# A change to a kernel

A Trainium2 kernel in raw Bass. Each change is traced through the code before it is run; then its result is given, and at the end why.

## The inputs

From the reference program:

~~~python
D_MODEL = 2048
BATCH = 1
SEQ = 512
DEPTH = 1
DEC_BATCH = 8
DEC_SEQ = 8
PAST_LEN = 2048
PAGE_SIZE = 128
ATT_WIDTH = D_MODEL // 2
SSM_WIDTH = D_MODEL - ATT_WIDTH
HEAD_DIM = 128
N_ATT_HEADS = ATT_WIDTH // HEAD_DIM
SSM_GROUP = 16
N_SSM_GROUPS = SSM_WIDTH // SSM_GROUP
SSM_STATE = 64
D_FF = 4 * D_MODEL
Q_BLOCK = 128
ALPHA = (2 * DEPTH) ** 0.25
BETA = (8 * DEPTH) ** -0.25
LN_EPS = 1e-5
N_MOD = 6
IN_COLS = 3 * ATT_WIDTH + N_ATT_HEADS + SSM_WIDTH
SCALE = HEAD_DIM ** -0.5
FORGET_BIAS_LO = 2.0
FORGET_BIAS_HI = 10.0
kernel_name = "fox_s5_parallel_heads_deepnorm_adaln_step"
~~~

The reference program's inputs, by name, type and shape:

~~~text
x_prompt: float32 [1, 512, 2048]
x_sample: float32 [8, 8, 2048]
c_prompt: float32 [1, 2048]
c_sample: float32 [8, 2048]
cache_k: float32 [1, 160, 128, 8, 128]
cache_v: float32 [1, 160, 128, 8, 128]
cache_logf: float32 [1, 160, 128, 8]
state_ssm_re: float32 [1, 8, 64, 64]
state_ssm_im: float32 [1, 8, 64, 64]
page_table: int32 [8, 16]
w_ada: float32 [1, 2048, 12288]
b_ada: float32 [1, 12288]
w_in: float32 [1, 2048, 4104]
b_f: float32 [1, 8]
w_o: float32 [1, 2048, 2048]
a_re: float32 [1, 64, 64]
a_im: float32 [1, 64, 64]
log_dt: float32 [1, 64]
b_re: float32 [1, 64, 64, 16]
b_im: float32 [1, 64, 64, 16]
c_re: float32 [1, 64, 16, 64]
c_im: float32 [1, 64, 16, 64]
d_skip: float32 [1, 64, 16]
w_glu: float32 [1, 64, 16, 32]
b_glu: float32 [1, 64, 32]
ln1_g: float32 [1, 2048]
ln1_b: float32 [1, 2048]
w_up: float32 [1, 2048, 8192]
w_down: float32 [1, 8192, 2048]
ln2_g: float32 [1, 2048]
ln2_b: float32 [1, 2048]
~~~

## The kernel

This version passes the check below. Parts that the changes do not touch are left out, as marked.

~~~python
import math
from contextlib import ExitStack
import concourse.bass as bass
from concourse import mybir
ALU = mybir.AluOpType
ACT = mybir.ActivationFunctionType
AX = mybir.AxisListType
F32 = mybir.dt.float32
F32R = mybir.dt.float32r
I32 = mybir.dt.int32
P = 128
D = 2048
KC = D // P
SEQ = 512
NB = 8
NQ = 8
NS = NB * NQ
NT = SEQ // P
TILES = NT + 1
H = 8
DH = 128
AW = H * DH
# ... lines 23 to 25 left out
G = 64
GC = 16
# ... lines 28 to 31 left out
GP = G // 2
# ... lines 33 to 36 left out
SCALE = DH ** -0.5
# ... lines 38 to 45 left out
NR = 3
NW = 3
GK = 2
CW = 512
# ... lines 50 to 61 left out
def program(nc, a, o):
    with ExitStack() as ctx:
        base = 16512
        end = 229368
        def at(name, shape, off, dt=F32):
            n = 4
            for s in shape[1:]:
                n *= s
            assert base + off + n <= end, (name, base + off + n, end)
            return nc.alloc_sbuf_tensor_at(name, shape, dt, offset=base + off)
# ... lines 72 to 92 left out
        def S(name):
            if name in REUSED:
                name = REUSED[name][0]
            if name not in sems:
                sems[name] = ctx.enter_context(nc.semaphore(name))
            return sems[name]
# ... lines 99 to 106 left out
        W0 = 20224
        ident = const("ident", [P, P])
# ... lines 109 to 113 left out
        ones = const("ones", [1, P])
# ... lines 115 to 120 left out
        logf = const("logf", [H, SEQ + NS])
# ... lines 122 to 129 left out
        SL = GK * CW * 4
# ... lines 131 to 134 left out
        X0 = W0 + (NR + 2 * NW + 3) * SL
# ... lines 136 to 139 left out
        ps = [ctx.enter_context(nc.psum_tensor(f"ps{i}", [P, 512], F32)) for i in range(8)]
# ... lines 141 to 160 left out
        qTs = at("qTs", [P, H, NS], R0 + 61440)
        kTs = at("kTs", [P, H, NS], R0 + 63488)
# ... lines 163 to 172 left out
        PJ = [("k", AW, 0), ("k", AW + CW, 1), ("q", 0, 0), ("q", CW, 1),
              ("v", 2 * AW, 0), ("v", 2 * AW + CW, 1), ("u", 3 * AW + H, 0), ("u", 3 * AW + H + CW, 1)]
        NGC = KC // GK
# ... lines 176 to 191 left out
        def split_act(e, g, gl, first, hid):
            e.wait_ge(*raw_count(g))
            if not first:
                e.wait_ge(S("w_used"), g - NW + 1)
            nc.scalar.activation(whi[gl % NW][:, :, :], rawt(g)[:, :, :], ACT.Copy).then_inc(S("w_hi"), 1)
        def split_dve(e, g, gl):
            e.wait_ge(S("w_hi"), g + 1)
            nc.vector.tensor_tensor(wlo[gl % NW][:, :, :], rawt(g)[:, :, :],
                                    whi[gl % NW][:, :, :].bitcast(F32), ALU.subtract).then_inc(S("w_lo"), 1)
# ... lines 201 to 204 left out
        def pe_chunk(e, c, g0, gl0, kinds, nk, hi, lo, sm, free, after=None, need=None, close=True, end=None,
                     tiles=range(TILES), where=bank):
            for gi in range(nk // GK if end is None else end):
                e.wait_ge(S("w_lo"), g0 + gi + 1)
                hw, lw = whi[(gl0 + gi) % NW], wlo[(gl0 + gi) % NW]
                for k2 in range(GK):
                    k = gi * GK + k2
                    for t in tiles:
# ... lines 213 to 231 left out
                        if t == tiles[-1] and k2 == GK - 1:
                            mm.then_inc(S("w_used"), 1)
# ... lines 234 to 237 left out
        def norm_dve(e, own, name, src, t, wait, rnd=0, dst=None, st=None):
# ... lines 239 to 252 left out
            dst = src[0:r, :] if dst is None else dst
# ... lines 254 to 286 left out
        def turn_keep(e, t):
            for i, (tt, q) in enumerate(GROUPS):
# ... lines 289 to 291 left out
                if t < NT:
                    dst, src = xv[:, 4 * q:4 * q + 4, t * P:t * P + P], ps[4 + i % 2][:, :].rearrange(
                        "p (k n) -> p k n", k=4)
                else:
                    dst, src = xsv[:, 8 * q:8 * q + 8, :], ps[4 + i % 2][:, :].rearrange("p (k n) -> p k n", k=8)
                nc.scalar.activation(dst, src, ACT.Copy).then_inc(S("a_val"), 1)
        def modulate(e, own, j):
# ... lines 299 to 312 left out
            for k in (4 * j + 1, 4 * j + 3):
                e.wait_ge(S("m_hi"), k + j + 1)
                nc.vector.tensor_tensor(xlo[:, k, :], xv[:, k, :], xhi[:, k, :].bitcast(F32),
                                        ALU.subtract).then_inc(S("m_low"), 1)
            e.wait_ge(S("m_hi"), 5 * j + 5)
            nc.vector.tensor_tensor(xsm[:, ks, NS:2 * NS], xsv[:, ks, :], xsm[:, ks, 0:NS].bitcast(F32),
                                    ALU.subtract).then_inc(S("m_low"), 1)
# ... lines 320 to 326 left out
        def modulate_low(e, k):
            e.wait_ge(S("m_hi"), k + k // 4 + 1)
            nc.gpsimd.tensor_tensor(xlo[:, k, :], xv[:, k, :], xhi[:, k, :].bitcast(F32),
                                    ALU.subtract).then_inc(S("m_lo"), 1)
# ... lines 331 to 367 left out
        def turn_pool(e, name, i):
            e.wait_ge(S(name + "_hi"), i + 1)
            nc.gpsimd.tensor_tensor(turn_dst(i, 1), turn_src(i), turn_dst(i, 0).bitcast(F32),
                                    ALU.subtract).then_inc(S(name + "_lo"), 1)
# ... lines 372 to 398 left out
        def gate_dma(e, ev):
# ... lines 400 to 404 left out
            cols = slice(q * CW, q * CW + CW)
            e.wait_ge(S("gate_row"), i + 1)
            e.dma_start(gate_d[i // 4, :, cols], gstage[:, i % 2, :]).then_inc(S(f"gate_out{i % 2}"), 16)
        def gate_prompt(half, cs):
            return gate_d[half, 0:1, cs].to_broadcast([P, cs.stop - cs.start])
        def gate_sample(half, cs):
            return gate_d[half, 1:1 + NB, cs].unsqueeze(1).to_broadcast([NB, NQ, cs.stop - cs.start])
        def ada_evac(e, own, ev):
            kind, m = ev
            i = gate_index(m)
            if kind == "turn":
# ... lines 416 to 420 left out
                nc.vector.tensor_tensor(m4, m4, badaT[:, x:x + 4].unsqueeze(2).to_broadcast([P, 4, 9]),
# ... lines 422 to 427 left out
        def ada_event_pe(e, ev):
            kind, m = ev
            i = gate_index(m)
            if kind == "turn":
# ... lines 432 to 436 left out
                for b in range(4):
                    mm = nc.tensor.transpose(ps[7][:, b * P:b * P + P], gpart[m % 2][:, b * P:b * P + P], ident[:, :])
# ... lines 439 to 441 left out
            for b in range(4):
                mm = nc.tensor.transpose(ps[7][0:1 + NB, b * P:b * P + P], modT[:, 4 * ORD[m] + b, :], ident[:, :])
# ... lines 444 to 461 left out
                ada_event_pe(e, ev)
        tok = at("tok", [64, 3, AW], X0)
        usb = at("usb", [P, 8, NQ, NB], X0 + 12288)
        lfo = at("lfo", [P, TILES, H], X0 + 14336)
# ... lines 466 to 472 stand in the diff
        psum_ = at("psum_", [P, 4 * H], X0 + 61568)
        prc = at("prc", [P, 4 * H], X0 + 61696)
        NGT = len(PJ) * NGC
        def p_sp(e):
            e.wait_ge(S("w_used"), NGT)
            e.wait_ge(S("fcum"), 1)
            for r in (0, 32):
                e.dma_start(nraw[r:r + H, :], nfc[:, 0:SEQ]).then_inc(S("bf_in"), 16)
            ada_ready(e)
            e.wait_ge(S("csum_out0"), 64)
            e.wait_ge(S("csum_out1"), 64)
            e.wait_ge(S("w_used"), NGT)
            for i, src in enumerate([qs_d, o["k_sample"][0].rearrange("b q h d -> (b q) (h d)"), us_d]):
                e.dma_start(tok[:, i, :], src).then_inc(S("tok_in"), 16)
            e.wait_ge(S("ust_out"), 128)
            for i, n in enumerate(["a_re", "a_im"]):
                e.dma_start(prmr[:, i, :], a[n][0].rearrange("(gp r) n -> gp (r n)", r=2)).then_inc(S("prm_in"), 16)
            e.dma_start(ldi[:, :], a["log_dt"]).then_inc(S("prm_in"), 16)
            e.dma_start(d32i[:, :], a["d_skip"][0].rearrange("(gp r) c -> gp (r c)", r=2)).then_inc(S("prm_in"), 16)
            for i in range(2):
                e.dma_start(bgi[:, i, :, :], a["b_glu"][0][:, i * GC:(i + 1) * GC].rearrange(
                    "(k r) e -> k r e", k=8)).then_inc(S("prm_in"), 16)
            for i, n in enumerate(["c_re", "c_im"]):
# ... lines 496 to 500 left out
            for i, n in enumerate(["b_re", "b_im"]):
                e.dma_start(bt[:, i, :, :], a[n][0].rearrange("(gp r) n c -> (r n) gp c", r=2)).then_inc(
                    S("bt_in"), 16)
            e.wait_ge(S("tok_ev"), 2)
            e.wait_ge(S("usb_out"), 128)
            e.wait_ge(S("lf_out"), 32)
            e.wait_ge(S("k_out0"), 32)
            e.wait_ge(S("k_out1"), 32)
            for s in range(T):
                e.dma_start(U[s * GC:s * GC + GC, :, :], u_d.rearrange("(g c) s j -> s c g j", c=GC)[s]).then_inc(
# ... lines 511 to 532 stand in the diff
            e.wait_ge(S("lfo"), 1)
            e.dma_start(o["logf_prompt"][0, 0].rearrange("(t p) h -> p t h", p=P), lfo[:, 0:NT, :]).then_inc(
                S("lf_out"), 16)
            e.dma_start(o["logf_sample"][0].rearrange("b q h -> (b q) h"), lfo[0:NS, NT, :]).then_inc(S("lf_out"), 16)
            for t in range(NT):
                e.wait_ge(S("kout"), 2 * t + 2)
                e.dma_start(o["k_prompt"][0, 0, t * P:t * P + P].rearrange("s h d -> s (h d)"),
                            kout[t][:, :]).then_inc(S(f"k_out{t % 2}"), 16)
# ... lines 541 to 546 left out
            sh = [P, GP, GC]
            kr, ki = (prm[:, i, :].unsqueeze(2).to_broadcast(sh) for i in (12, 13))
            for (dst, x1, x2, op) in ((0, 0, 1, ALU.subtract), (1, 1, 0, ALU.add)):
                own(nc.gpsimd.tensor_tensor(bb[:, dst], kr, bt[:, x1], ALU.mult))
                own(nc.gpsimd.tensor_tensor(bbt[:, :, :], ki, bt[:, x2], ALU.mult))
                ins = nc.gpsimd.tensor_tensor(bb[:, dst], bb[:, dst], bbt[:, :, :], op)
                if dst == 0:
# ... lines 554 to 557 left out
            e.wait_ge(S("cc"), 2)
            for i in range(2):
                done = ("Y_re", "Y_im")[i]
                for k in range(2):
                    gs = slice(GH * k, GH * k + GH)
                    sh = [P, GH, T, GC]
                    pr, pi = (P9[:, 1:, x, gs].rearrange("p t g -> p g t").unsqueeze(3).to_broadcast(sh)
                              for x in (0, 1))
                    cr, ci = (cc[:, x, gs, :].unsqueeze(2).to_broadcast(sh) for x in (0, 1))
                    y = Y[i][:, gs, 1:, :]
                    nc.gpsimd.tensor_tensor(y, (cr, ci)[i], pr, ALU.mult)
                    own(nc.gpsimd.tensor_tensor(ytmp[:, :, :, :], (ci, cr)[i], pi, ALU.mult))
# ... lines 570 to 600 stand in the diff
                for b in range(4):
# ... lines 602 to 612 stand in the diff
                    if h >= 1:
                        e.wait_ge(S("p_exp"), 4 * (h - 1) + i + 1)
                    nc.tensor.matmul(ps[i][:, 0:w], hsel[:, h, :], nhl[:, 0:w], start=True, stop=True)
                    nc.tensor.matmul(ps[i][:, 0:w], qT[:, h, i * P:i * P + P], kT[:, h, 0:w], start=False, stop=True,
                                     skip_group_check=True).then_inc(S("p_s"), 1)
            def turn(h):
                for i in range(NT):
# ... lines 620 to 622 left out
                        e.wait_ge(S("p_T"), n - 1)
                    for k in range(i + 1):
                        mm = nc.tensor.transpose(ps[4 + i % 2][:, k * P:k * P + P], pb[h % 2][:, i, k * P:k * P + P],
                                                 ident[:, :])
# ... lines 627 to 649 stand in the diff
                        mm.then_inc(S("c_T"), 1)
# ... lines 651 to 671 stand in the diff
                    e.wait_ge(S("p_s"), n + 1)
                    d = ps[i][:, i * P:i * P + P]
                    own(nc.vector.tensor_tensor(d, d, diag[:, :], ALU.add))
                    nc.vector.tensor_reduce(pmx[:, n:n + 1], ps[i][:, 0:(i + 1) * P], AX.X, ALU.max,
                                            negate=True).then_inc(S("p_mx"), 1)
            def inverses(h):
                for n in range(4 * h, 4 * h + NT):
                    e.wait_ge(S("p_exp"), n + 1)
# ... lines 680 to 688 stand in the diff
                    prm_angle(e, own)
                if h == 1:
                    prm_gain(e, own)
# ... lines 692 to 702 stand in the diff
                for i in tiles:
                    n = 4 * h + i
                    e.wait_ge(S("p_mx"), n + 1)
                    w = (i + 1) * P
# ... lines 707 to 719 left out
                                         ps[4 + i % 2][:, 0:(i + 1) * P].rearrange("p (k n) -> p k n", n=P),
                                         ACT.Copy).then_inc(S("p_T"), 1)
            exps(0, range(NT))
            shares(0)
# ... lines 724 to 736 stand in the diff
                        nc.scalar.activation(Y[i][:, :, 0, :], cT, ACT.Copy, scale=(1.0, -1.0)[i])
                        nc.scalar.activation(cc[:, i], cT, ACT.Copy, scale=(1.0, -1.0)[i]).then_inc(S("cc"), 1)
                if h == H - 1:
                    e.wait_ge(S("powers"), 1)
# ... lines 741 to 743 left out
                nc.scalar.activation(qT[:, h, :], ps[6 + h % 2][:, :], ACT.Copy).then_inc(S("p_o"), 1)
        kpad_d = scratch("kpad_d", (G, GC, 15 * GC))
        zs_d = scratch("zs_d", (AW, T, NJ))
        GH = GP // 2
        NX = GP // 2
        Y = [at(f"Y{i}", [P, GP, T + 1, GC], W0 + 18432 * i) for i in range(2)]
        Sj = at("Sj", [P, NJ, 2, GP], W0 + 36864)
        ytmp = at("ytmp", [P, GH, T, GC], W0 + 36864)
        bbt = at("bbt", [P, GP, GC], W0 + 119296)
        dd = at("dd", [32, GP, 32], W0 + 115200)
        expi = at("expi", [P, GP], R0 + 61056, I32)
        expw = at("expw", [P, 3, GP], R0 + 60672)
        Z = at("Z", [P, G, NJ], W0 + 36864)
        Hd = at("Hd", [P, 2, GP, NJ], W0 + 92160)
        craw = at("craw", [P, 2, 4, P], W0 + 36864)
        Kst = at("Kst", [32, GP, T * GC], W0 + 92160)
        Kbd = at("Kbd", [P, 2, GP, 32], W0 + 75776)
# ... lines 761 to 768 left out
        Hst = at("Hst", [P, NCH + 1, 2, GP], R0 + 16384)
        bb = at("bb", [P, 2, GP, GC], W0 + 111104)
        bt = at("bt", [P, 2, GP, GC], W0 + 40960)
        cc = at("cc", [P, 2, GP, GC], W0 + 115200)
        Mb = [at(f"Mb{i}", [P, 8, P], R0 + 33280 + 4096 * i) for i in range(3)]
        P9 = at("P9", [P, T + 1, 2, GP], R0 + 49664)
        PR = at("PR", [P, 2, GP, T], R0 + 56064)
        hs = at("hs", [P, 2, NB, GP], R0 + 47616)
        prm = at("prm", [P, 16, GP], R0 + 51968)
        rt = at("rt", [P, 2, 2, GP], R0 + 54016)
        prmr = at("prmr", [GP, 2, P], R0 + 54528)
        h0 = at("h0", [P, 2, NB, GP], R0 + 45568)
        bgi = at("bgi", [8, 2, 8, GC], R0 + 58112)
        bgT = at("bgT", [P, 2, 8], R0 + 59392)
        d32 = at("d32", [32, GP], R0 + 59776)
        d32i = at("d32i", [GP, 32], R0 + 59904)
        ldi = at("ldi", [1, G], R0 + 60032)
        eye16 = at("eye16", [32, GC], R0 + 60288)
        dT = at("dT", [32, GC], R0 + 60352)
        L16 = at("L16", [P, 2, GP], R0 + 60416)
# ... lines 789 to 795 stand in the diff
        assert pos[0] + 4096 <= W0
        adx = [at(f"adx{i}", [P, GK, CW], W0 + 73728 + 4096 * i) for i in range(4)]
        selj = at("selj", [P, 32], FIN0)
        GW = 2 * NGP
# ... lines 800 to 846 left out
        def p_done(e):
            e.wait_ge(S("p_o"), H)
            e.wait_ge(S("tok_ev"), 2)
# ... lines 850 to 853 left out
            e.wait_ge(S("ust_out"), 128)
            e.wait_ge(S("v_out"), 64)
        def s_sp(e):
# ... lines 857 to 859 left out
            for i, n in enumerate(["state_ssm_re", "state_ssm_im"]):
                for k in range(2):
                    e.dma_start(h0r[:, i, k, :], a[n][0, 4 * k:4 * k + 4].rearrange(
                        "b (gp r) n -> (b gp) (r n)", r=2)).then_inc(S("prm_in"), 16)
# ... lines 864 to 912 left out
            for i, n in enumerate(["ssm_re", "ssm_im"]):
# ... lines 914 to 916 left out
                e.dma_start(o[n + "_prompt"][0, 0].rearrange("(gp r) n -> gp (r n)", r=2),
                            hout[0:GP, i, 2, :]).then_inc(S("st_out"), 16)
# ... lines 919 to 928 left out
        def s_pe(e):
# ... lines 930 to 963 left out
            e.wait_ge(S("prm_in"), 160)
# ... lines 965 to 967 left out
            mm.then_inc(S("prm_T"), 1)
# ... lines 969 to 997 left out
            def states():
                e.wait_ge(S("hs"), 1)
                for i in range(2):
                    for k in range(2):
                        nc.tensor.transpose(ps[0][:, (2 * i + k) * P:(2 * i + k + 1) * P],
                                            hs[:, i, 4 * k:4 * k + 4, :].rearrange("p b g -> p (b g)"), ident[:, :])
                    mm = nc.tensor.transpose(ps[1][0:GP, i * P:i * P + P], Hst[:, NCH, i, :], ident[:, :])
# ... lines 1005 to 1007 left out
            def outputs(b):
# ... lines 1009 to 1011 left out
                for q in range(4):
# ... lines 1013 to 1017 left out
                    for i in range(2):
                        for r in range(2):
                            rp = slice(r * 64, r * 64 + 64)
# ... lines 1021 to 1072 left out
        def x_part(e, own, b):
            gs = slice(2 * b, 2 * b + 2)
            sh = [P, 2, T, GC]
            side = b < XP
            tab = ps[3][:, :].rearrange("p (i g t) -> p i g t", i=2, g=GP) if side else PR
            pr, pi = (tab[:, k, gs, :].unsqueeze(3).to_broadcast(sh) for k in (0, 1))
            mid = [ps[2][:, i * 256:i * 256 + 256].rearrange("p (q t c) -> p q t c", q=2, t=T) if side else
                   (xtmp, xtmp2)[i][:, :, :, :] for i in (0, 1)]
            br, bi = (bb[:, k, gs, :].unsqueeze(2).to_broadcast(sh) for k in (0, 1))
# ... lines 1082 to 1090 left out
            nc.vector.tensor_tensor(xr_, xr_, mid[0], ALU.subtract).then_inc(S("X_re"), 1)
# ... lines 1092 to 1105 left out
            own(V.tensor_scalar(expi[:, :], n, 2.0 ** 23, 127.0 * 2.0 ** 23, ALU.mult, ALU.add))
            own(V.scalar_tensor_tensor(out, q, 1.0, expi[:, :].bitcast(F32), ALU.add, ALU.mult))
        (LDT, ARE, AIM, ARD, ANG, MAG, RED, K0, SIN, COS, DEN, NR_, KRE, KIM, T1, T2) = (
            prm[:, i, :] for i in range(16))
        LR, LI = P9[:, 1, 0, :], P9[:, 1, 1, :]
# ... lines 1111 to 1122 stand in the diff
            own(V.tensor_tensor(ARD, ARE, LDT, ALU.mult))
            own(V.tensor_tensor(ANG, AIM, LDT, ALU.mult))
            exp_to(own, MAG, ARD)
        def prm_angle(e, own):
# ... lines 1127 to 1142 left out
        def prm_gain(e, own):
            own(V.tensor_tensor(DEN, ARE, ARE, ALU.mult))
            own(V.tensor_tensor(T2, AIM, AIM, ALU.mult))
# ... lines 1146 to 1152 left out
            own(V.tensor_tensor(KRE, NR_, ARE, ALU.mult))
            own(V.tensor_tensor(T2, LI, AIM, ALU.mult))
            own(V.tensor_tensor(KRE, KRE, T2, ALU.add))
            own(V.tensor_tensor(KRE, KRE, DEN, ALU.mult))
            own(V.tensor_tensor(KIM, LI, ARE, ALU.mult))
            own(V.tensor_tensor(T2, NR_, AIM, ALU.mult))
            own(V.tensor_tensor(KIM, KIM, T2, ALU.subtract))
            V.tensor_tensor(KIM, KIM, DEN, ALU.mult).then_inc(S("gain"), 1)
            e.wait_ge(S("gain"), 1)
        def prm_powers(e, own):
            for k in range(2, T + 1):
                sh = [P, 2, GP]
                V.tensor_tensor(rt[:, 0], P9[:, k - 1], LR.unsqueeze(1).to_broadcast(sh), ALU.mult)
                own(V.tensor_tensor(rt[:, 1], P9[:, k - 1], LI.unsqueeze(1).to_broadcast(sh), ALU.mult))
                V.tensor_tensor(P9[:, k, 0], rt[:, 0, 0], rt[:, 1, 1], ALU.subtract)
# ... lines 1168 to 1171 left out
        def s_dve(e):
            own = owns["dve"]
            V = nc.vector
            V.tensor_reduce(selj[:, :], ident[:, :].rearrange("p (j i) -> p i j", j=4), AX.X, ALU.add).then_inc(
# ... lines 1176 to 1190 left out
            e.wait_ge(S("eye16"), 1)
            dsh = [32, GP, 32]
            V.tensor_tensor(dd[:, :, :], ident[0:32, 0:32].unsqueeze(1).to_broadcast(dsh),
                            d32[:, :].unsqueeze(2).to_broadcast(dsh), ALU.mult).then_inc(S("s_prm"), 1)
            e.wait_ge(S("prm_T"), 2)
            nc.vector.tensor_copy(h0[:, :, :, :].rearrange("p i b g -> p (i b g)"), ps[2][:, :]).then_inc(
                S("prm_ev"), 1)
            e.wait_ge(S("prm_ev"), 2)
            e.wait_ge(S("S_ev"), NX)
            own(V.memset(Hst[:, 0, :, :], 0.0))
            sh = [P, 2, GP]
            l8r, l8i = (P9[:, T, i, :].unsqueeze(1).to_broadcast(sh) for i in (0, 1))
            V.tensor_tensor(rt[:, 0], P9[:, T], l8r, ALU.mult)
            own(V.tensor_tensor(rt[:, 1], P9[:, T], l8i, ALU.mult))
            V.tensor_tensor(L16[:, 0], rt[:, 0, 0], rt[:, 1, 1], ALU.subtract)
# ... lines 1206 to 1208 left out
            full = [P, HC, GP]
            f8r, f8i = (P9[:, T, i, :].unsqueeze(1).to_broadcast(full) for i in (0, 1))
# ... lines 1211 to 1218 left out
            V.tensor_tensor(od[:, :, 0], od[:, :, 0], tmp[:, :, 0], ALU.subtract)
            own(V.tensor_tensor(od[:, :, 1], od[:, :, 1], tmp[:, :, 1], ALU.add))
            l16r, l16i = (L16[:, i].unsqueeze(1).to_broadcast(sh) for i in (0, 1))
            for j in range(0, NCH, 2):
# ... lines 1223 to 1225 left out
                V.tensor_tensor(Hst[:, j + 2, 0], rt[:, 0, 0], rt[:, 1, 1], ALU.subtract)
# ... lines 1227 to 1254 left out
            V.tensor_copy(hout[0:GP, :, 2, :], ps[1][0:GP, 0:2 * P].rearrange("p (i n) -> p i n", i=2)).then_inc(
# ... lines 1256 to 1263 left out
            V.tensor_tensor(pre[:, :, :], offs[:, :].unsqueeze(2).to_broadcast([P, H, PAGE]), pre[:, :, :],
                            ALU.subtract).then_inc(S("D"), 1)
# ... lines 1266 to 1273 left out
        def s_act(e):
# ... lines 1275 to 1312 left out
            def sigmoids(q):
                if q == 0:
                    e.wait_ge(S("h_out"), 3)
                for n in range(4 * q, 4 * q + 4):
# ... lines 1317 to 1319 left out
                    nc.scalar.activation(z, ps[6 * (n % 2) + 1][:, 0:GLN], ACT.Sigmoid,
                                         bias=bgT[:, 1, k:k + 1]).then_inc(S("sig"), 1)
# ... lines 1322 to 1332 left out
        RING = 12
        KTB = [0, 1, 5, 6]
        PTB = [7, 5]
        KG = PAST // 512
# ... lines 1337 to 1362 left out
        def page_list():
            keys = lambda i: [("cache_k", i // KG, i % KG * 4 + k, ("kturn_d", H * i + H)) for k in range(4)]
# ... lines 1365 to 1371 left out
        def cache_pages(e, ns):
            loads = page_list()
            e.wait_ge(S("pages_in"), 16)
            for n in ns:
# ... lines 1376 to 1379 left out
                if k < PAGES:
                    c = b * PAGES + k
                    r = e.value_load(pages[0:1, c:c + 1], min_val=0, max_val=NPOOL - 1)
                    dst, src = pg[n % RING][:, :], a[cache][0][bass.ds(r, 1)].rearrange("o p h d -> (o p) (h d)")
                else:
                    dst, src = pg[n % RING][0:NQ, :], o["v_sample"][0, b].rearrange("q h d -> q (h d)")
                e.dma_start(dst, src).then_inc(S(f"page{n % RING}"), 16)
# ... lines 1387 to 1416 left out
        def bias(e, b):
# ... lines 1418 to 1430 left out
            lo = slice(32, 32 + H)
            nc.gpsimd.tensor_tensor(dhl[lo, :], draw[lo, :], dhl[lo, :].bitcast(F32), ALU.subtract).then_inc(
                S("d_lo"), 1)
        def d_pe(e):
# ... lines 1435 to 1479 left out
            def values(b, xs):
# ... lines 1481 to 1487 left out
                def turn_p(k):
# ... lines 1489 to 1492 left out
                    nc.tensor.transpose(ps[PTB[m % 2]][0:rows, 0:P], sc[b % 2][:, k * P:k * P + rows],
                                        ident[:, :]).then_inc(S("pt_t"), 1)
# ... lines 1495 to 1711 left out
        def f_sp(e):
# ... lines 1713 to 1718 left out
            for i, t in enumerate(FT):
                dst = (o["y_prompt"][0, t * P:t * P + P] if t < NT else o["y_sample"].rearrange("b q d -> (b q) d"))
                for half in range(2):
                    cs = slice(half * (D // 2), (half + 1) * (D // 2))
                    e.wait_ge(S("y_row"), B("y_row") + 2 * i + half + 1)
                    e.dma_start(dst[:, cs], yt[0:tile_rows(t), t, cs]).then_inc(S("out"), 16)
            e.wait_ge(S("out"), 32 * TILES)
        def stream(e, split, chunks, evac, after=None):
# ... lines 1727 to 1739 left out
        def last_high(e, x):
            e.wait_ge(*raw_count(FG + x))
            e.wait_ge(S("w_used"), FUSED[x])
            nc.scalar.activation(FHI[x][:, :, :], raw[(FG + x) % NR][:, :, :], ACT.Copy).then_inc(S("w_hi"), 1)
        def last_low(e, x):
            e.wait_ge(S("w_hi"), FG + FS.index(x) + 1)
            nc.vector.tensor_tensor(FLO[x][:, :, :], raw[(FG + x) % NR][:, :, :], FHI[x][:, :, :].bitcast(F32),
                                    ALU.subtract).then_inc(S("w_lo"), 1)
# ... lines 1748 to 1751 left out
        def f_pool(e):
# ... lines 1753 to 1774 left out
            e.dma_start(brow[1][:, :], a["ln1_b"][:, D // 2:].to_broadcast([P, D // 2])).then_inc(S("gb_in"), 16)
            e.dma_start(grow[:, :], a["ln1_g"].to_broadcast([P, D])).then_inc(S("gb_in"), 16)
            e.dma_start(brow[0][:, :], a["ln1_b"][:, 0:D // 2].to_broadcast([P, D // 2])).then_inc(S("gb_in"), 16)
# ... lines 1778 to 1799 left out
            def last_rows():
                for n in range(1, 4):
                    gate_rows(n)
                e.wait_ge(S("w_used"), UP_END)
                e.dma_start(g2row[0][:, :], gate_prompt(1, slice(0, D))).then_inc(S("g2_in"), 16)
                e.dma_start(g2row[1][0:NS, :], gate_sample(1, slice(0, D))).then_inc(S("g2_in"), 16)
                e.dma_start(grow2[:, :], a["ln2_g"].to_broadcast([P, D])).then_inc(S("last_in"), 16)
                e.dma_start(brow2[:, :], a["ln2_b"].to_broadcast([P, D])).then_inc(S("last_in"), 16)
            for f in range(NF):
# ... lines 1809 to 1812 left out
                for i, t in enumerate(RT):
                    e.wait_ge(S("r_hi"), B("r_hi") + 4 * f + i + 1)
                    nc.gpsimd.tensor_tensor(rlo[f % 2][:, t, :], rv[f % 2][:, t, :],
                                            rhi[f % 2][:, t, :].bitcast(F32), ALU.subtract).then_inc(S("r_lo"), 1)
        def mix_part(i, lo):
            if i < 4:
                ks = slice(4 * i, 4 * i + 4)
                dst = (xhi, xlo)[lo][:, ks, :]
# ... lines 1821 to 1824 left out
            dst = xsm[:, 8 * i - 32:8 * i - 24, lo * NS:lo * NS + NS]
# ... lines 1826 to 1828 left out
        def mix_high(e, parts):
            for i in parts:
                dst, src = mix_part(i, 0)
                nc.scalar.activation(dst, src, ACT.Copy).then_inc(S("mix_hi"), 1)
        def mix_low(e, eng, parts, done):
            for i in parts:
                e.wait_ge(S("mix_hi"), B("mix_hi") + i + 1)
                dst, src = mix_part(i, 1)
                eng.tensor_tensor(dst, src, mix_part(i, 0)[0].bitcast(F32), ALU.subtract).then_inc(S(done), 1)
        def mix_ready(e):
            e.wait_ge(S("mix_lo_v"), B("mix_lo_v") + 6)
        def f_act(e):
# ... lines 1841 to 1844 left out
            def sample_low(ch):
                _, c, g0, ng, n = ch
                e.wait_ge(S("w_used"), g0 + ng)
                nc.scalar.activation(yt[0:NS, NT, n * CW:n * CW + CW], ps[bank_b(4, c)][64:128, :],
                                     ACT.Copy).then_inc(S("half"), 1)
            def evac_o(ch):
# ... lines 1851 to 1853 left out
                e.wait_ge(S("w_used"), g0 + ng)
# ... lines 1855 to 1887 left out
            def evac_f(ch):
                kind, c, g0, ng, x = ch
                e.wait_ge(S("w_used"), g0 + ng)
# ... lines 1891 to 1964 left out
        def f_pe(e):
# ... lines 1966 to 1992 left out
            for t in TB:
                acc = ps[bank_b(t, c)]
                for gi in range(ng - NW, ng):
# ... lines 1996 to 2010 left out
                    if t == NT:
                        mm.then_inc(S("w_used"), 1)
# ... lines 2013 to 2071 left out
        def f_dve(e):
# ... lines 2073 to 2139 left out
            def evac_tiles(ch, ts):
# ... lines 2141 to 2145 left out
                for t in ts:
# ... lines 2147 to 2154 left out
                    else:
                        if t == TA[-1]:
                            e.wait_ge(S("w_used"), g0 + ng)
# ... lines 2158 to 2227 left out
            def split_f(g):
                if g in TURN_AT:
                    f = TURN_AT[g]
                    e.wait_ge(S("rs_hi"), f + 1)
                    V.tensor_tensor(rsm[f % 2][:, :, NS:], ps[bank(0, up_chunk(f))][:, 0:4 * NS].rearrange(
                        "p (k n) -> p k n", k=4), rsm[f % 2][:, :, 0:NS].bitcast(F32), ALU.subtract).then_inc(
# ... lines 2234 to 2312 left out
        def _(e):
# ... lines 2314 to 2316 left out
            e.dma_start(bf[:, :], a["b_f"].rearrange("o h -> h o")).then_inc(S("bf_in"), 16)
# ... lines 2318 to 2347 left out
        def _(e):
# ... lines 2349 to 2385 left out
            nc.gpsimd.tensor_tensor(wfl[:, :, 0:H], wfr[:, :, :], wfh[:, :, 0:H].bitcast(F32),
                                    ALU.subtract).then_inc(S("wf"), 1)
# ... lines 2388 to 2391 left out
            for c, (kind, col, half) in enumerate(PJ):
                hs = slice(half * CW, half * CW + CW)
                e.wait_ge(S("csum"), c + 1)
                dst = {"q": qs_d, "u": us_d, "k": o["k_sample"][0].rearrange("b q h d -> (b q) (h d)"),
                       "v": o["v_sample"][0].rearrange("b q h d -> (b q) (h d)")}[kind]
                e.dma_start(dst[:, hs], csum[c % 2][:, :]).then_inc(S(f"csum_out{c % 2}"), 16)
                if kind == "u":
                    for t in range(NT):
                        e.wait_ge(S(f"out{t}"), c + 1)
                        r0 = half * CW + t * P
                        e.dma_start(u_d[r0:r0 + P, :, 0:NCH], ust[:, t, :, :]).then_inc(S("ust_out"), 16)
# ... lines 2403 to 2408 left out
            e.wait_ge(S("ust_out"), 128)
            e.wait_ge(S("csum_out0"), 64)
            e.wait_ge(S("csum_out1"), 64)
# ... lines 2412 to 2415 left out
        def evac(c, t, eng, kind, half):
            src = ps[bank(t, c)]
            if kind in "qk":
                dst = (qT if kind == "q" else kT)[:, half * 4 + t, :]
            elif kind == "u":
                dst = ust[:, t, :, :]
                src = src[:, :].rearrange("p (j s) -> p s j", s=T)
            else:
                dst = vtok[:, t, half * CW:half * CW + CW]
# ... lines 2425 to 2433 left out
        def _(e):
# ... lines 2435 to 2458 left out
            NGT = len(PJ) * NGC
            e.wait_ge(S("fcum"), 1)
            for g in range(NGT + LAG):
# ... lines 2462 to 2465 left out
                if g >= NGC + LAG - 1 and (g - LAG + 1) % NGC == 0:
                    c = (g - LAG + 1) // NGC - 1
                    kind, _, half = PJ[c]
                    e.wait_ge(S("w_used"), NGC * (c + 1))
# ... lines 2470 to 2472 left out
                    if kind == "u" and half == 1:
                        e.wait_ge(S("ust_out"), 64)
# ... lines 2475 to 2540 left out
        def _(e):
# ... lines 2542 to 2570 left out
            e.wait_ge(S("bf_in"), 16)
            own(nc.vector.tensor_scalar(logf[:, 0:SEQ], ps[6][0:H, :], bf[:, 0:1], None, ALU.add))
            own(nc.vector.tensor_scalar(logf[:, SEQ:], ps[7][0:H, 0:NS], bf[:, 0:1], None, ALU.add))
            nc.vector.tensor_tensor(logf[:, SEQ:], logf[:, SEQ:], ps[7][0:H, NS:2 * NS], ALU.add).then_inc(S("lg"), 1)
# ... lines 2575 to 2586 left out
            NGT = len(PJ) * NGC
            for g in range(NGT + LAG):
                if g >= 3 and ada_events(g - 3):
                    ada_evac(e, own, ada_events(g - 3))
                if g >= NGC + LAG - 1 and (g - LAG + 1) % NGC == 0:
# ... lines 2592 to 2596 left out
                    if kind == "u" and half == 1:
                        e.wait_ge(S("ust_out"), 64)
# ... lines 2599 to 2627 left out
~~~

## The check

Each version is built for the chip and then run in the instruction-level simulator with its race detector on. The run must end, and the outputs must be finite and agree with the reference within bounds. A version can fail by a data race, a semaphore race, a deadlock, NaN or inf, wrong values, a read of memory that it has not written, or a refusal by the build. The simulator fills memory that was never written with NaN and refuses most reads of bytes that still belong to an earlier tile.

## Change 1, to the kernel above

~~~diff
--- before.py
+++ after.py
@@ -466,7 +466,7 @@
         kout = [at(f"kout{i}", [P, AW], X0 + (16384, 20480, 0, 8192)[i]) for i in range(NT)]
         hsel = at("hsel", [40, H, P], X0 + 24576, F32R)
         nraw = at("nraw", [40, SEQ], X0 + 45056)
-        nhl = at("nhl", [40, SEQ], X0 + 4096, F32R)
+        nhl = at("nhl", [40, SEQ], W0 + 45056, F32R)
         pb = [at(f"pb{i}", [P, 4, 512], X0 + 28672 + 8192 * i) for i in range(2)]
         pT = [at(f"pT{i}", [P, 4, 512], X0 + 45056 + 8192 * i) for i in range(2)]
         pmx = at("pmx", [P, 4 * H], X0 + 61440)
@@ -511,22 +511,9 @@
                     S("U_in"), 16)
         def p_pool(e):
             own = owns["pool"]
-            e.wait_ge(S("w_used"), NGT)
-            own(nc.gpsimd.memset(hsel[:, :, :].bitcast(F32), 0.0))
-            for r in (0, 32):
-                own(nc.gpsimd.tensor_copy(hsel[r:r + H, :, :],
-                                          ident[r:r + H, r:r + H].unsqueeze(2).to_broadcast([H, H, P])))
             ada_ready(e)
             nc.gpsimd.tensor_tensor(eye16[:, :], ident[0:32, 0:16], ident[0:32, 16:32], ALU.add).then_inc(
                 S("eye16"), 1)
-            e.wait_ge(S("tokT"), 3)
-            own(nc.gpsimd.memset(nhl[:, :].bitcast(F32), 0.0))
-            e.wait_ge(S("bf_in"), 48)
-            lo = slice(32, 32 + H)
-            own(nc.gpsimd.tensor_copy(nhl[0:H, :], nraw[0:H, :]))
-            own(nc.gpsimd.tensor_copy(nhl[lo, :], nraw[lo, :]))
-            nc.gpsimd.tensor_tensor(nhl[lo, :], nraw[lo, :], nhl[lo, :].bitcast(F32), ALU.subtract).then_inc(
-                S("hsel"), 1)
             e.wait_ge(S("usb"), 1)
             for k in range(8):
                 e.dma_start(u_d[k * P:k * P + P, :, NCH:NJ], usb[:, k, :, :]).then_inc(S("usb_out"), 16)
@@ -570,31 +557,16 @@
                     nc.gpsimd.tensor_tensor(y, y, ytmp[:, :, :, :], (ALU.add, ALU.subtract)[i]).then_inc(S(done), 1)
                     e.wait_ge(S(done), k + 1)
         def p_pe(e):
-            e.wait_ge(S("tok_in"), 48)
             ada_ready(e)
             for t in range(NT):
                 e.wait_ge(S(f"out{t}"), len(PJ))
             e.wait_ge(S("csum"), len(PJ))
-            for i in range(3):
-                for b in range(8):
-                    mm = nc.tensor.transpose(ps[2 + i][:, b * 64:b * 64 + 64], tok[:, i, b * P:b * P + P],
-                                             ident[0:64, 0:64])
-                mm.then_inc(S("tokT"), 1)
-            e.wait_ge(S("prm_in"), 96)
-            e.wait_ge(S("eye16"), 1)
-            for i in range(2):
-                nc.tensor.transpose(ps[0][:, i * 32:i * 32 + 32], prmr[:, i, :], ident[0:GP, 0:GP])
-            nc.tensor.matmul(ps[0][:, 64:128], ones[:, :], ldi[:, :], start=True, stop=True)
-            nc.tensor.transpose(ps[0][0:32, 256:288], d32i[:, :], ident[0:GP, 0:GP])
-            for i in range(2):
-                mm = nc.tensor.transpose(ps[0][:, 128 + 8 * i:136 + 8 * i], bgi[:, i, :, :].rearrange("k r e -> k (r e)"),
-                                    ident[0:8, 0:8])
-            mm.then_inc(S("prm_T"), 1)
             e.wait_ge(S("fcum"), 1)
             for t in range(NT):
-                nc.tensor.transpose(ps[5][:, t * H:t * H + H], logf[:, t * P:t * P + P], ident[0:H, 0:H])
-            nc.tensor.transpose(ps[5][0:NS, NT * H:NT * H + H], logf[:, SEQ:], ident[0:H, 0:H]).then_inc(S("lfT"), 1)
-            for n in range(2 * NT):
+                nc.tensor.transpose(ps[4][:, 288 + t * H:288 + t * H + H], logf[:, t * P:t * P + P], ident[0:H, 0:H])
+            nc.tensor.transpose(ps[4][0:NS, 288 + NT * H:288 + NT * H + H], logf[:, SEQ:], ident[0:H, 0:H]).then_inc(
+                S("lfT"), 1)
+            def kturns(n):
                 t, hh = n // 2, n % 2
                 if n >= 2:
                     e.wait_ge(S("kout"), n - 1)
@@ -602,11 +574,8 @@
                     mm = nc.tensor.transpose(ps[6 + n % 2][:, b * P:b * P + P],
                                              kT[:, 4 * hh + b, t * P:t * P + P], ident[:, :])
                 mm.then_inc(S("kturn"), 1)
-            e.wait_ge(S("hsel"), 1)
-            e.wait_ge(S("tok_ev"), 2)
-            e.wait_ge(S("usb"), 1)
-            e.wait_ge(S("lfo"), 1)
-            e.wait_ge(S("prm_ev"), 1)
+            for n in range(NT):
+                kturns(n)
             def scores(h):
                 for i in range(NT):
                     w = (i + 1) * P
@@ -627,23 +596,50 @@
                     mm.then_inc(S("p_t"), 1)
             def values(h):
                 e.wait_ge(S("p_T"), 4 * h + 4)
+                if h >= 1:
+                    e.wait_ge(S("cc"), 2)
                 if h >= 2:
                     e.wait_ge(S("p_o"), h - 1)
-                else:
-                    e.wait_ge(S("cc"), h + 1)
+                if h == 0:
+                    e.wait_ge(S("kout"), 2 * NT)
                 for k in range(NT):
                     mm = nc.tensor.matmul(ps[6 + h % 2][:, k * P:SEQ], vtok[:, k, h * DH:h * DH + DH],
                                           pT[h % 2][:, k, k * P:SEQ], start=k == 0, stop=k == NT - 1,
                                           skip_group_check=True)
                 mm.then_inc(S("p_acc"), 1)
+            e.wait_ge(S("hsel"), 1)
             scores(0)
+            scores(1)
+            e.wait_ge(S("tok_in"), 48)
+            e.wait_ge(S("kout"), NT)
+            for i in range(3):
+                for b in range(8):
+                    mm = nc.tensor.transpose(ps[5 + i][:, b * 64:b * 64 + 64], tok[:, i, b * P:b * P + P],
+                                             ident[0:64, 0:64])
+                mm.then_inc(S("tokT"), 1)
+            e.wait_ge(S("prm_in"), 96)
+            e.wait_ge(S("eye16"), 1)
+            for i in range(2):
+                nc.tensor.transpose(ps[4][:, i * 32:i * 32 + 32], prmr[:, i, :], ident[0:GP, 0:GP])
+            nc.tensor.matmul(ps[4][:, 64:128], ones[:, :], ldi[:, :], start=True, stop=True)
+            nc.tensor.transpose(ps[4][0:32, 256:288], d32i[:, :], ident[0:GP, 0:GP])
+            for i in range(2):
+                mm = nc.tensor.transpose(ps[4][:, 128 + 8 * i:136 + 8 * i], bgi[:, i, :, :].rearrange("k r e -> k (r e)"),
+                                    ident[0:8, 0:8])
+            mm.then_inc(S("prm_T"), 1)
+            e.wait_ge(S("tok_ev"), 2)
+            e.wait_ge(S("usb"), 1)
+            for n in range(NT, 2 * NT):
+                kturns(n)
+            e.wait_ge(S("lfo"), 1)
+            e.wait_ge(S("prm_ev"), 1)
             for h in range(H):
-                if h + 1 < H:
+                if 1 <= h < H - 1:
                     scores(h + 1)
                 turn(h)
-                if h == 0:
+                if h == 1:
                     e.wait_ge(S("c_raw"), 256)
-                    e.wait_ge(S("kout"), 2 * NT)
+                    e.wait_ge(S("p_o"), 1)
                     for i in range(2):
                         for k in range(4):
                             mm = nc.tensor.transpose(ps[6 + i][:, k * P:k * P + P], craw[:, i, k, :], ident[:, :])
@@ -651,21 +647,34 @@
                 values(h)
         def p_dve(e):
             own = owns["dve"]
+            e.wait_ge(S("w_used"), NGT)
             ada_ready(e)
-            for i, dst in enumerate([qTs, kTs]):
-                e.wait_ge(S("tokT"), i + 1)
-                nc.vector.tensor_scalar(dst[:, :, :], ps[2 + i][:, :].rearrange("p (b n) -> p b n", b=8),
-                                        SCALE if i == 0 else 1.0, None, ALU.mult).then_inc(S("tok_ev"), 1)
-            e.wait_ge(S("tokT"), 3)
-            nc.vector.tensor_copy(usb[:, :, :, :], ps[4][:, :].rearrange("p (k b t) -> p k t b", k=8, b=NB)).then_inc(
-                S("usb"), 1)
-            e.wait_ge(S("lfT"), 1)
-            own(nc.vector.tensor_copy(lfo[:, 0:NT, :], ps[5][:, 0:NT * H].rearrange("p (t h) -> p t h", h=H)))
-            nc.vector.tensor_copy(lfo[0:NS, NT, :], ps[5][0:NS, NT * H:NT * H + H]).then_inc(S("lfo"), 1)
-            e.wait_ge(S("csum_out0"), 64)
-            e.wait_ge(S("csum_out1"), 64)
-            e.wait_ge(S("ust_out"), 128)
-            prm_rows(e)
+            own(nc.vector.memset(hsel[:, :, :].bitcast(F32), 0.0))
+            for r in (0, 32):
+                own(nc.vector.tensor_copy(hsel[r:r + H, :, :],
+                                          ident[r:r + H, r:r + H].unsqueeze(2).to_broadcast([H, H, P])))
+            own(nc.vector.memset(nhl[:, :].bitcast(F32), 0.0))
+            e.wait_ge(S("bf_in"), 48)
+            lo = slice(32, 32 + H)
+            own(nc.vector.tensor_copy(nhl[0:H, :], nraw[0:H, :]))
+            own(nc.vector.tensor_copy(nhl[lo, :], nraw[lo, :]))
+            nc.vector.tensor_tensor(nhl[lo, :], nraw[lo, :], nhl[lo, :].bitcast(F32), ALU.subtract).then_inc(
+                S("hsel"), 1)
+            def turned_rows():
+                e.wait_ge(S("lfT"), 1)
+                own(nc.vector.tensor_copy(lfo[:, 0:NT, :], ps[4][:, 288:288 + NT * H].rearrange("p (t h) -> p t h", h=H)))
+                nc.vector.tensor_copy(lfo[0:NS, NT, :], ps[4][0:NS, 288 + NT * H:288 + NT * H + H]).then_inc(S("lfo"), 1)
+                for i, dst in enumerate([qTs, kTs]):
+                    e.wait_ge(S("tokT"), i + 1)
+                    nc.vector.tensor_scalar(dst[:, :, :], ps[5 + i][:, :].rearrange("p (b n) -> p b n", b=8),
+                                            SCALE if i == 0 else 1.0, None, ALU.mult).then_inc(S("tok_ev"), 1)
+                e.wait_ge(S("tokT"), 3)
+                nc.vector.tensor_copy(usb[:, :, :, :], ps[7][:, :].rearrange("p (k b t) -> p k t b", k=8, b=NB)).then_inc(
+                    S("usb"), 1)
+                e.wait_ge(S("csum_out0"), 64)
+                e.wait_ge(S("csum_out1"), 64)
+                e.wait_ge(S("ust_out"), 128)
+                prm_rows(e)
             def maxima(h):
                 for i in range(NT):
                     n = 4 * h + i
@@ -680,9 +689,12 @@
                     nc.vector.reciprocal(prc[:, n:n + 1], psum_[:, n:n + 1]).then_inc(S("p_sum"), 1)
             maxima(0)
             inverses(0)
+            maxima(1)
+            turned_rows()
             prm_exp(e, own)
+            inverses(1)
             for h in range(H):
-                if h + 1 < H:
+                if 1 <= h < H - 1:
                     maxima(h + 1)
                     inverses(h + 1)
                 if h == 0:
@@ -692,11 +704,13 @@
                 if h == 2:
                     prm_powers(e, own)
         def p_act(e):
-            for n in range(2 * NT):
+            def keys(n):
                 t, hh = n // 2, n % 2
                 e.wait_ge(S("kturn"), n + 1)
                 nc.scalar.activation(kout[t][:, hh * 512:hh * 512 + 512], ps[6 + n % 2][:, :], ACT.Copy).then_inc(
                     S("kout"), 1)
+            for n in range(NT):
+                keys(n)
             def exps(h, tiles):
                 if h >= 2:
                     e.wait_ge(S("p_t"), 4 * (h - 1))
@@ -724,13 +738,16 @@
             for h in range(H):
                 if h + 1 < H:
                     exps(h + 1, (0, 1, 2))
+                if h == 0:
+                    for n in range(NT, 2 * NT):
+                        keys(n)
                 if h >= 2:
                     e.wait_ge(S("p_acc"), h - 1)
                 turned(h, range(NT))
                 if h + 1 < H:
                     exps(h + 1, (3,))
                     shares(h + 1)
-                if h == 0:
+                if h == 1:
                     for i in range(2):
                         e.wait_ge(S("c_T"), i + 1)
                         cT = ps[6 + i][:, :].rearrange("p (g c) -> p g c", g=GP)
@@ -789,7 +806,7 @@
         h0r = at("h0r", [P, 2, 2, P], R0 + 16384)
         hout = at("hout", [P, 2, 3, P], W0 + 118784)
         zr = at("zr", [P, 8, T, NJ], R0 + 16384)
-        XP = 4
+        XP = 8
         GLN = T * NJ // 2
         adw = [at(f"adw{i}", [P, GK, CW], R0 + 33280 + 4096 * i) for i in range(3)]
         gparw = [at(f"gparw{i}", [P, CW], pos[0] + 2048 * i) for i in range(2)]
@@ -1111,12 +1128,12 @@
         V = nc.vector
         def prm_rows(e):
             e.wait_ge(S("prm_T"), 1)
-            nc.vector.tensor_copy(LDT[0:64], ps[0][0:64, 64:128].rearrange("p (g r) -> p g r", r=2)[:, :, 0])
-            nc.vector.tensor_copy(LDT[64:128], ps[0][64:128, 64:128].rearrange("p (g r) -> p g r", r=2)[:, :, 1])
-            nc.vector.tensor_copy(ARE, ps[0][:, 0:32])
-            nc.vector.tensor_copy(AIM, ps[0][:, 32:64])
-            nc.vector.tensor_copy(bgT[:, :, :], ps[0][:, 128:144].rearrange("p (h k) -> p h k", h=2))
-            nc.vector.tensor_copy(d32[:, :], ps[0][0:32, 256:288]).then_inc(S("prm_ev"), 1)
+            nc.vector.tensor_copy(LDT[0:64], ps[4][0:64, 64:128].rearrange("p (g r) -> p g r", r=2)[:, :, 0])
+            nc.vector.tensor_copy(LDT[64:128], ps[4][64:128, 64:128].rearrange("p (g r) -> p g r", r=2)[:, :, 1])
+            nc.vector.tensor_copy(ARE, ps[4][:, 0:32])
+            nc.vector.tensor_copy(AIM, ps[4][:, 32:64])
+            nc.vector.tensor_copy(bgT[:, :, :], ps[4][:, 128:144].rearrange("p (h k) -> p h k", h=2))
+            nc.vector.tensor_copy(d32[:, :], ps[4][0:32, 256:288]).then_inc(S("prm_ev"), 1)
         def prm_exp(e, own):
             e.wait_ge(S("prm_ev"), 1)
             exp_to(own, LDT, LDT)
~~~

### Trace

1. The diff, in order.
   - `nhl` moves from X0+4096 to W0+45056.
   - The Pool block that builds `hsel` and `nhl` is removed, along with its waits on `w_used`, `tokT` and `bf_in`.
   - PE: the token and parameter transposes move after `scores(1)`. Tokens go to ps[5..7] and parameters to ps[4]. The logf transposes go to ps[4] columns 288 up. The kturns are split 4+4, and the `craw` transposes move to h==1.
   - DVE: builds `hsel`/`nhl`, and `turned_rows` runs after `maxima(1)`.
   - ACT: `keys` is split 4+4, and the `cc` copies move to h==1.
   - XP goes from 4 to 8. `prm_rows` reads ps[4].

2. `nhl` space. It takes 512*4 = 2048 bytes, so W0+45056..47104. X0 = W0+12*4096 = W0+49152. `craw` is W0+36864..40960, `bt` is 40960..45056 and `ytmp` is 36864..45056. All three end at or below the start. `Sj` and `Z` cover it, but only in the later phase. The earlier owner of that slot is in left-out lines. DVE waits `w_used` NGT and `ada_ready` before the memset. No printed line shows a collision.

3. `hsel` and `nhl` on DVE. Does each op fit the engine? The operands are SBUF, start at partitions 0 or 32, and the two inputs of the subtraction both start at 32. Every step but the last goes through `own`, and the last increments `hsel`. `bf_in` 48 is one `bf` load plus two `nraw` loads, whose DMAs depend only on `w_used` and `fcum`. PE waits `hsel` 1 before `scores(0)`. This closes. `nraw` overlaps pT[0], which is first written by `turned(0)`, long after.

4. `eye16` on Pool loses the `w_used` wait. Pool's own projection program ends with waits on `ust_out` 128, `csum_out0` 64 and `csum_out1` 64, and `ada_ready` follows. The write is one op, and PE waits `eye16` 1. Closed.

5. Deadlock check.
   - PE does kturns(0..3), and ACT does keys(0..3) to kout=4. PE waits `hsel`, then runs scores(0) into ps[0..3]. DVE does maxima(0), ACT exps(0), DVE inverses(0).
   - scores(1) needs p_exp 1..4, supplied by exps(0). DVE maxima(1) follows, then `turned_rows`, fed by the PE token and parameter transposes.
   - PE waits tok_ev 2 and usb 1, then runs kturns(4..7). ACT reaches keys(4..7) after exps(1,(0,1,2)), which need only maxima(1).
   - DVE inverses(1) waits p_exp 8, from exps(1,(3,)) after turned(0). turned(0) needs turn(0), which needs lfo and prm_ev, both incremented before inverses(1). No cycle.

6. h==1. PE runs scores(2), turn(1), then waits c_raw 256 and p_o 1. p_o 1 comes from ACT at the end of h=0, after values(0), which waited kout 8. ACT at h=1 finishes turned(1), exps(2,(3,)) and shares(2), then takes c_T and increments `cc` to 2. values(1) waits cc 2. The Pool side waits cc 2 too, with `gain` from DVE at h==1. At the last head, h=7, `h < H - 1` skips scores(8). All eight score sets are issued: 0, 1, then 2..7.

7. Banks 6 and 7. The token transposes write ps[5], ps[6] and ps[7] after kout 4, so the four key copies have been read. kturns(4) into ps[6] comes after tok_ev 2, and ps[7] after usb 1. The `craw` transposes into ps[6] follow p_o 1, and into ps[7] follow kout 8. values(2) into ps[6] follows cc 2. Closed.

8. `tok` against kout[2] at X0+0 and kout[3] at X0+8192. ACT writes kout[2] after kturn 5. That increment follows the token transposes on PE, whose matmuls complete in program order. Closed.

9. Bank 4. PE writes ps[4] columns 288..328 for logf and increments `lfT`. DVE reads them in `turned_rows`: `e.wait_ge(S("lfT"), 1)`, then two copies from `ps[4][:, 288:...]`, then `lfo`. PE next writes ps[4] at columns 0..64, 64..128, 128..144 and 256..288.
   - Does a wait put those writes after DVE's reads? The waits ahead of them are `hsel` 1, p_exp 1..4, tok_in 48, kout 4, prm_in 96 and eye16 1.
   - None is incremented by DVE after the lfo copies. p_exp 4 derives from maxima(0), before them. `e.wait_ge(S("lfo"), 1)` stands after the parameter transposes and after kturns(4..7).
   - In the other direction, DVE's lfo copies wait only on `lfT`, which fired long before.

10. Bytes or banks? The columns are disjoint, so no value is overwritten. Both accesses fall in the same 2 KiB bank and the same quadrants. The Trainium skill, page "PSUM — Partial Sum Buffer", states that a TensorE write and a VectorE read of one bank × quadrant collide even at disjoint columns, and that guarding is by bank × quadrant. The old code kept logf in ps[5] and the parameters in ps[0].

11. Does timing keep them apart? After scores(1), PE has 24 token transposes to run, while DVE has the tail of maxima(1) and two short copies. DVE may well finish first. That is a margin of time, not an order.

12. Later uses of ps[4] and ps[5]: turn(0) comes after lfo, tok_ev 2 and prm_ev 1. Closed.

13. XP = 8. For b in 4..7, `tab` becomes ps[3], whose view is 2*32*8 = 512 columns and so covers every group, and `mid` becomes halves of ps[2]. The printed subtraction has one PSUM input. The hand-over of ps[2] and ps[3] between PE and DVE is in left-out lines, so nothing is claimed from it.

14. Weighing. No cycle, no unwritten read and no value change appears. The one fault on the printed lines is the unordered pair on ps[4]: DVE's logf copies against PE's parameter transposes. The forecast is a PSUM bank conflict reported as a race, with real doubt, since the columns are disjoint and the likely timing separates the accesses.

Verdict before the run: it fails with a data race (chance of passing: 42 in 100).

### Result

The version failed with a data race.

~~~text
PsumBankConflict: PSUM bank conflict (core 0): PE WRITE(ps4) and the earlier DVE READ(ps4) both use PSUM bank 4, partitions 0-31, and nothing orders them: the earlier instruction is DVE instruction #256 and engine PE is only synchronized with DVE instructions through #243.
Prior Instruction I-26320 : DVE TensorCopy wait:S[lfT]>=1 out=[dt.float32@lfo_110_set:[[40, 128], [1, 32]]] in=[dt.float32@ps4_set+288:[[512, 128], [1, 32]]]  update:S[dve_own]++1
Current Instruction I-11911 :  PE Matmult wait:S[eye16]>=1 out=[dt.float32@ps4_set:[[512, 128], [1, 32]]] in=[dt.float32@ident_49_set:[[128, 32], [1, 32]], dt.float32@prmr_160_set:[[256, 32], [1, 128]]] start_tensor_calc=True stop_tensor_calc=True is_transpose=True tile_size=(32, 128) tile_position=(0, 0) 
~~~

## Trying a fix

Step 9 found it: PE's `prmr` transpose into `ps4`, held by `eye16`, is unordered against DVE #256, the first `lfo` copy. PE knows DVE only through #243. This repair orders both copies before it: the existing `lfo` wait moves ahead of the parameter block.

~~~diff
--- before.py
+++ after.py
@@ -619,4 +619,5 @@
                 mm.then_inc(S("tokT"), 1)
             e.wait_ge(S("prm_in"), 96)
+            e.wait_ge(S("lfo"), 1)
             e.wait_ge(S("eye16"), 1)
             for i in range(2):
@@ -632,5 +633,4 @@
             for n in range(NT, 2 * NT):
                 kturns(n)
-            e.wait_ge(S("lfo"), 1)
             e.wait_ge(S("prm_ev"), 1)
             for h in range(H):
~~~

`lfo` is incremented by the second copy, and `own` completes the first, so all parameter writes follow both reads. DVE reaches the copies after `maxima(1)`, which needs only `scores(1)` and `lfT`; both precede the moved wait, so no cycle arises. Counts and space are unchanged. Later uses of `ps[4]` stay ordered. The remaining doubt is a hidden second fault, chiefly `XP = 8` on `ps[2]` and `ps[3]`, whose hand-over is in left-out lines. Chance of passing: 84 in 100.

The patched version passed the check.

The run confirms that the moved `lfo` wait removes the fault and that the deadlock and hidden fault weighed in the forecast do not appear in the check; the patched version was not run on a chip. This is a cure: PE's first parameter write to `ps[4]` now follows both reads. It gives up the overlap of PE's parameter transposes with DVE's `lfo` copies and with what DVE runs before them, such as `maxima(1)`. An order is not the only repair that the rule allows: separate banks for logf and the parameters, as before the change, would also remove this pair, if the chosen bank is free at that point.

One sentence of the argument against a cycle needs correcting. It is the first `lfo` copy that waits on `lfT`, not `maxima(1)`, and DVE also runs `inverses(0)` before `maxima(1)`, which waits for `p_exp` 1..4. `scores(1)` waits for the same counts ahead of the moved wait, so the conclusion stands.

## Why change 1 failed

The rule is the one in the Trainium skill's PSUM page: order accesses of two engines by bank and quadrant, not by address. Before the change, separate banks kept logf and the parameters apart, and the `lfo` and `prm_ev` waits stood before `scores(0)`. A chip is at risk too: the page measured a hardware error and mostly wrong data for reads that overlap a TensorE write. Whether they overlap here was not run.

The trace in hindsight. Step 9 decided it, by listing each PE wait before the parameter transposes and finding `lfo` waited on too late. Step 10 made that a fault through the bank and quadrant rule. The result settles the doubt in steps 11 and 14: likely timing is not order for the check. The patched version keeps the `nhl` address, the bank 6 and 7 handovers and XP = 8, so those did not fail the check. Steps 2 and 13 left the earlier owner of the `nhl` slot and the handover of ps[2] and ps[3] open, since both rest on lines that are not printed.

To carry over. When a change packs a second use into a PSUM bank, list the waits between any two accesses that different engines make to that bank and quadrant, in either direction and read against read included, even at disjoint columns. A wait placed after the later access orders nothing for it.
